# A change to a kernel

A Trainium2 kernel in Tile. Each change is traced through the code before it is run; then its result is given, and at the end why.

## The inputs

From the reference program:

~~~python
D_MODEL = 1024
BATCH = 1
SEQ = 2048
DEPTH = 1
DEC_BATCH = 1
DEC_SEQ = 256
PAST_LEN = 128
MIX_WIDTH = D_MODEL
MLA_HEADS = 8
QK_NOPE_DIM = 64
QK_ROPE_DIM = 32
V_HEAD_DIM = 64
Q_LORA_RANK = 256
KV_LORA_RANK = 128
KV_A_DIM = KV_LORA_RANK + QK_ROPE_DIM
QK_HEAD_DIM = QK_NOPE_DIM + QK_ROPE_DIM
MLA_WIDTH = MLA_HEADS * V_HEAD_DIM
ROPE_THETA = 10000.0
Q_BLOCK = 128
SSD_HEADS = 8
SSD_HEAD_DIM = 64
SSD_WIDTH = SSD_HEADS * SSD_HEAD_DIM
SSD_GROUPS = 2
HEADS_PER_GROUP = SSD_HEADS // SSD_GROUPS
D_STATE = 128
D_CONV = 5
CHUNK = 128
CONV_DIM = SSD_WIDTH + 2 * SSD_GROUPS * D_STATE
D_IN_PROJ = Q_LORA_RANK + KV_A_DIM + SSD_WIDTH + CONV_DIM + 2 * SSD_HEADS
IN_SPLITS = [Q_LORA_RANK,
             Q_LORA_RANK + KV_A_DIM,
             Q_LORA_RANK + KV_A_DIM + SSD_WIDTH,
             Q_LORA_RANK + KV_A_DIM + SSD_WIDTH + CONV_DIM]
D_FF = -(-8 * D_MODEL // (3 * 256)) * 256
EPS = 1e-6
kernel_name = 'hymba_mla_ssd_bidir_encoder'
~~~

The reference program's inputs, by name, type and shape:

~~~text
x_prompt: float32 [1, 2048, 1024]
x_sample: float32 [1, 256, 1024]
attn_norm_g: float32 [1, 1024]
w_in: float32 [1, 1024, 1968]
q_a_norm_g: float32 [1, 256]
w_q_b: float32 [1, 256, 768]
kv_a_norm_g: float32 [1, 128]
w_kv_b: float32 [1, 128, 1024]
conv_w: float32 [1, 5, 1024]
conv_b: float32 [1, 1024]
dt_bias: float32 [1, 2, 8]
a_log: float32 [1, 2, 8]
d_skip: float32 [1, 8]
ssd_norm_g: float32 [1, 512]
attn_out_norm_g: float32 [1, 512]
w_out: float32 [1, 1024, 1024]
ffn_norm_g: float32 [1, 1024]
w_gate: float32 [1, 1024, 2816]
w_up: float32 [1, 1024, 2816]
w_down: float32 [1, 2816, 1024]
final_norm_g: float32 [1024]
~~~

## The kernel

This version passes the check below. Parts that the changes do not touch are left out, as marked.

~~~python
import math
from collections import deque
from contextlib import ExitStack
import numpy as np
import concourse.bass as bass
import concourse.tile as tile
from concourse import mybir
from concourse._compat import with_exitstack
F32 = mybir.dt.float32
F32R = mybir.dt.float32r
I32 = mybir.dt.int32
AF = mybir.ActivationFunctionType
ALU = mybir.AluOpType
AX = mybir.AxisListType
PSUM = bass.MemoryType.PSUM
DRAM = bass.MemoryType.DRAM
P = 128
D = 1024
KD = D // P
NH = 8
NOPE, ROPE, VD = 64, 32, 64
QKD = NOPE + ROPE
QL, KVL = 256, 128
SH, SP, NG, NST = 8, 64, 2, 128
SW = SH * SP
NTAP = 5
CONVD = SW + 2 * NG * NST
FF = 2816
NF = FF // P
EPS = 1e-6
WA = QL + KVL + ROPE + 2 * SH
SCALE = QKD ** -0.5
MAGIC = float(0x5F3759DF)
GRID = 1.5 * 2.0 ** 11
@with_exitstack
def hymba_kernel(ctx: ExitStack, tc: tile.TileContext, io, seqs, dbg=None):
    nc = tc.nc
    T = sum(x.shape[0] for x, _ in seqs)
    NT = T // P
    tile_src, tile_dst, tile_pos, seq_tiles = [], [], [], []
    for x, y in seqs:
        first = len(tile_src)
        n = x.shape[0] // P
        seq_tiles.append((first, n))
        for i in range(n):
            tile_src.append(x[i * P:(i + 1) * P, :])
            tile_dst.append(y[i * P:(i + 1) * P, :])
            tile_pos.append(i)
    def blocks(size):
        out = []
        for first, n in seq_tiles:
            for i in range(0, n, size):
                out.append((first + i, min(size, n - i)))
        return out
    def falling(size):
        return sorted(blocks(size), key=lambda b: ([b[0] < a + n for a, n in seq_tiles].index(True), -b[0]))
    base = ctx.enter_context(tc.tile_pool(name="base", bufs=1))
    mixer = ExitStack()
    const = mixer.enter_context(tc.tile_pool(name="const", bufs=1))
    dram = ctx.enter_context(tc.tile_pool(name="dram", bufs=1, space=DRAM))
    later = []
    def cload(name, shape, src, pool=const, now=False):
        t = pool.tile(shape, F32, name=name)
        later.append(lambda: nc.sync.dma_start(t, src))
        if now:
            later.pop()()
        return t
    ident = cload("ident", [P, P], io["c_mats"][:, 0, :], base, True)
# ... lines 69 to 78 left out
    dtall = const.tile([P, NT, 16], F32, name="dtall")
    d_hT = {t0: dram.tile([P, 2, KD, nt * P], F32, name=f"d_hT{t0}") for t0, nt in blocks(2)}
    d_q = [dram.tile([QKD, 2, T], F32, name=f"d_q{h}") for h in range(NH)]
    d_k = [dram.tile([P, 2, T], F32, name=f"d_k{p}") for p in range(NH // 2)]
    d_kr = dram.tile([ROPE, 2, T], F32, name="d_kr")
    d_v = dram.tile([T, NH, P], F32, name="d_v")
    d_z, d_y, d_C, d_sb = ([dram.tile([P, SW if m != "C" else NG * P], F32, name=f"d_{m}{i}") for i in range(NT)] for m in ("z", "y", "C", "sb"))
    d_cum = dram.tile([3, 2 * NT, SH * (SH + 1) * P], F32, name="d_cum")
    d_off = dram.tile([4, 2 * NT, SH, P], F32, name="d_off")
    d_x2 = [dram.tile([P, D], F32, name=f"d_x2{i}") for i in range(NT)]
    def f(t):
        return t.bitcast(F32)
    def pool(stack, name, bufs, **kw):
        return stack.enter_context(tc.tile_pool(name=name, bufs=bufs, reuse_waits="tile", **kw))
    def mm3(ps, wh, wl, xh, xl, start, stop):
        nc.tensor.matmul(ps, wh, xh, start=start, stop=False)
        nc.tensor.matmul(ps, wh, xl, start=False, stop=False)
        nc.tensor.matmul(ps, wl, xh, start=False, stop=stop)
    def split_w(hi, lo, raw, eng="pool"):
        if eng == "pool":
            nc.gpsimd.tensor_scalar(hi, raw, 1.0, 0.0, op0=ALU.mult, op1=ALU.add)
        elif eng == "act":
            nc.scalar.activation(hi, raw, AF.Copy)
        else:
            nc.vector.tensor_copy(hi, raw)
        nc.vector.tensor_tensor(lo, raw, f(hi), op=ALU.subtract)
    def split_ps(hi, lo, ps, g=None):
        if g is None:
            nc.scalar.activation(hi, ps, AF.Copy)
            nc.vector.tensor_tensor(lo, ps, f(hi), op=ALU.subtract)
        else:
            nc.scalar.activation(hi, ps, AF.Copy, scale=g)
            nc.vector.scalar_tensor_tensor(lo, ps, g, f(hi), op0=ALU.mult, op1=ALU.subtract)
    def rsqrt(pool, ss, n, width, name):
        ms = pool.tile([P, n], F32, name="rs_ms", tag="rs_ms")
        y = pool.tile([P, n], F32, name="rs_y", tag="rs_y")
        u = pool.tile([P, n], F32, name="rs_u", tag="rs_u")
        nc.vector.tensor_scalar(ms, ss, 1.0 / width, EPS, op0=ALU.mult, op1=ALU.add)
        nc.vector.tensor_scalar(y.bitcast(I32), ms.bitcast(I32), -0.5, MAGIC, op0=ALU.mult, op1=ALU.add)
        for _ in range(3):
            nc.vector.scalar_tensor_tensor(u, y, -0.5, y, op0=ALU.mult, op1=ALU.mult)
            nc.vector.tensor_tensor(u, u, ms, op=ALU.mult)
            nc.vector.scalar_tensor_tensor(y, u, 1.5, y, op0=ALU.add, op1=ALU.mult)
        return y
    banks = pool(ctx, "banks", 1, space=PSUM)
    cycles = {"m": ["ma", "mb"], "t": ["ta", "ta", "tb"]}
    def bank(tag):
        if tag in cycles:
            cycles[tag].append(cycles[tag].pop(0))
            tag = cycles[tag][-1]
        return banks.tile([P, 512], F32, name=f"bank_{tag}", tag=tag, bufs={"ma": 2, "mb": 2, "ta": 2, "tb": 1, "o": 1}[tag])
    hpool = ExitStack()
    hp = pool(hpool, "h", 2, side="right")
    with ExitStack() as ph:
        wp = pool(ph, "a_w", 1)
        wp2 = pool(ph, "a_w2", 1)
        sb = pool(ph, "a_sb", 2)
        wa = wp.tile([P, 2, KD, 448], F32R, name="wa")[..., :WA]
        wz = wp.tile([P, 2, KD, SW], F32R, name="wz")
        wq = wp2.tile([P, 2, 2, NH * QKD], F32R, name="wq")
        wk = wp2.tile([P, 2, 2, NH * NOPE], F32R, name="wk")
        n_w = [0]
        def load_w(dst_hi, dst_lo, src, n):
            raw = sb.tile([P, 2, 512], F32, name="raw", tag="kq", bufs=5)
            nc.sync.dma_start(raw[:, :, :n], src)
            n_w[0] += 1
            split_w(dst_hi, dst_lo, raw[:, :, :n], "act" if n_w[0] % 3 == 0 else "pool")
        def x_rows(t0, nt, room=None):
            ss = sb.tile([P, nt], F32, name="ss", tag="ss")
            xs = []
            for i in range(nt):
                xt = sb.tile([P, D], F32, name="xt", tag="xt", bufs=4) if room is None else room[:, i, :]
                nc.sync.dma_start(xt, tile_src[t0 + i])
                xs.append(xt)
                junk = sb.tile([P, D], F32, name="junk", tag="junk", bufs=1)
                nc.scalar.activation(junk, xt, AF.Square, accum_out=ss[:, i:i + 1])
# ... lines 155 to 158 left out
        def x_turn(xs, nt, hT, k):
            n = nt * P
            ps = bank("t")
            for i in range(nt):
                nc.tensor.transpose(ps[:, i * P:(i + 1) * P], xs[i][:, k * P:(k + 1) * P], ident)
            for j, t in enumerate(hT):
                split_ps(t[:, 0, k, :], t[:, 1, k, :], ps[:, j * 256:(j + 1) * 256], g_attn[:, k:k + 1])
        def new_hT(nt):
            return [hp.tile([P, 2, KD, 256], F32R, name="hT", tag="hT") for _ in range(nt // 2)]
        def rope(src, nh, pos, name):
            cs = sb.tile([P, 2, 16], F32, name="cs", tag="cs", bufs=3)
            nc.sync.dma_start(cs, io["c_rope"][pos * P:(pos + 1) * P])
            v = src.rearrange("p h (t r) -> p h t r", t=2)
            a = sb.tile([P, nh, 2, 16], F32, name=f"rope_a{nh}", bufs=1)
            b = sb.tile([P, nh, 2, 16], F32, name=f"rope_b{nh}", bufs=1)
            cosb = cs[:, 0:1, :].rearrange("p o (t r) -> p o t r", t=1).to_broadcast([P, nh, 2, 16])
            sinb = cs[:, 1:2, :].rearrange("p o (t r) -> p o t r", t=1).to_broadcast([P, nh, 2, 16])
            nc.gpsimd.tensor_tensor(a, v, cosb, op=ALU.mult)
            nc.gpsimd.tensor_tensor(b, v, sinb, op=ALU.mult)
            nc.gpsimd.tensor_tensor(v[:, :, 0, :], a[:, :, 0, :], b[:, :, 1, :], op=ALU.subtract)
            nc.gpsimd.tensor_tensor(v[:, :, 1, :], a[:, :, 1, :], b[:, :, 0, :], op=ALU.add)
        def latent(t0, i, hT, ssl):
# ... lines 181 to 184 left out
            lat = sb.tile([P, WA], F32, name="lat", tag="lat", bufs=4)
            nc.scalar.activation(lat, ps[:, :WA], AF.Copy)
            junk2 = sb.tile([P, QL], F32, name="junk2", tag="junk2", bufs=1)
# ... lines 188 to 192 left out
        def gate(t0, i, hT):
            hT, c = hT[i // 2], slice(i % 2 * P, (i % 2 + 1) * P)
            ps = bank("m")
            for k in range(KD):
                mm3(ps, hT[:, 0, k, c], hT[:, 1, k, c], wz[:, 0, k, :], wz[:, 1, k, :], k == 0, k == KD - 1)
            z = sb.tile([P, SW], F32, name="z", tag="z")
            nc.scalar.activation(z, ps, AF.Silu)
            nc.sync.dma_start(d_z[t0 + i], z)
        def latent_turn(t0, nt, lats, ssl):
# ... lines 202 to 207 left out
            lT = sb.tile([P, 2, 3, 512], F32R, name="lT", tag="lT", bufs=1)
# ... lines 209 to 216 left out
            krs = sb.tile([P, 2, 512], F32R, name="kq", tag="kq", bufs=5)[:ROPE]
# ... lines 218 to 220 left out
        def keys(t0, nt, lT, p):
            n = nt * P
            ps = bank("m")
            c = slice(p * P, (p + 1) * P)
            mm3(ps[:, :n], wk[:, 0, 0, c], wk[:, 1, 0, c], lT[:, 0, 2, :n], lT[:, 1, 2, :n], True, True)
            ks = sb.tile([P, 2, 512], F32R, name="kq", tag="kq", bufs=5)
            split_ps(ks[:, 0, :n], ks[:, 1, :n], ps[:, :n])
            nc.sync.dma_start(d_k[p][:, :, t0 * P:t0 * P + n], f(ks)[:, :, :n])
        def vals(t0, i, lT):
            c = slice(i * P, (i + 1) * P)
            ps = bank("m")
            mm3(ps, lT[:, 0, 2, c], lT[:, 1, 2, c], wk[:, 0, 1, :], wk[:, 1, 1, :], True, True)
            vs = sb.tile([P, NH, 2, VD], F32R, name="vs", tag="vs")
            psv = ps.rearrange("p (h d) -> p h d", h=NH)
            split_ps(vs[:, :, 0, :], vs[:, :, 1, :], psv)
            nc.sync.dma_start(d_v[(t0 + i) * P:(t0 + i + 1) * P], f(vs).rearrange("p h t d -> p h (t d)"))
        def queries(t0, i, lT, qs):
            c = slice(i * P, (i + 1) * P)
            q = sb.tile([P, NH, QKD], F32, name="q", tag="q", bufs=4)
            for j in range(2):
                ps = bank("m")
                s = slice(j * 384, (j + 1) * 384)
                for k in range(2):
                    mm3(ps[:, :384], lT[:, 0, k, c], lT[:, 1, k, c], wq[:, 0, k, s], wq[:, 1, k, s], k == 0, k == 1)
                nc.scalar.activation(q[:, j * 4:(j + 1) * 4, :], ps[:, :384].rearrange("p (h d) -> p h d", h=4), AF.Copy, scale=SCALE)
            rope(q[:, :, NOPE:], NH, tile_pos[t0 + i], "q")
            qs[i] = q
        def query_turn(t0, nt, qs, h):
            n = nt * P
            ps = bank("t")
            for i in range(nt):
                nc.tensor.transpose(ps[:QKD, i * P:(i + 1) * P], qs[i][:, h, :], ident)
            qst = sb.tile([P, 2, 512], F32R, name="kq", tag="kq", bufs=5)[:QKD]
            split_ps(qst[:, 0, :n], qst[:, 1, :n], ps[:QKD, :n])
            nc.sync.dma_start(d_q[h][:, :, t0 * P:t0 * P + n], f(qst)[:, :, :n])
        def load_pair(w, src, n, k):
            load_w(w[:, 0, k:k + 2, :], w[:, 1, k:k + 2, :], src[:, k:k + 2, :], n)
        def load_rest():
            for k in range(0, KD, 2):
                load_pair(wz, io["w_z"], SW, k)
            load_w(wk[:, 0], wk[:, 1], io["w_kv"], 512)
            for j in range(2):
                s = slice(j * 384, (j + 1) * 384)
                load_w(wq[:, 0, :, s], wq[:, 1, :, s], io["w_q"][:, :, s], 384)
        bl = blocks(4)[::-1]
        with tc.manual_schedule(engines={mybir.EngineType.DVE}):
            room = sb.tile([P, 3, D], F32, name="room", tag="lT", bufs=1) if bl[0][1] < 4 else None
            xs, hT = x_rows(*bl[0], room), new_hT(bl[0][1])
            for k in range(0, KD, 2):
                load_pair(wa, io["w_a"], WA, k)
                x_turn(xs, bl[0][1], hT, k)
                x_turn(xs, bl[0][1], hT, k + 1)
        load_rest()
        for job in later:
            job()
        todo = deque()
        for b, (t0, nt) in enumerate(bl):
            n = nt * P
            if b == 1:
                nc.sync.dma_start(d_cum.rearrange("q g x -> (q g) x"), io["c_zero"])
            nxt = bl[b + 1] if b + 1 < len(bl) else None
            ssl = sb.tile([P, 2, nt], F32, name="ssl", tag="ssl")
            lats = []
            for i in range(nt):
                lats.append(latent(t0, i, hT, ssl))
                for _ in range(4 if i else 0):
                    if todo:
                        todo.popleft()()
            while todo:
                todo.popleft()()
            if nxt:
                for j, t in enumerate(hT):
                    nc.sync.dma_start(d_hT[t0 + 2 * j], f(t))
                xs = x_rows(*nxt)
            gates = deque(lambda i=i: gate(t0, i, hT) for i in range(nt))
            for i in range(nt // 2 if b else nt):
                gates.popleft()()
            lT = latent_turn(t0, nt, lats, ssl)
            qs = {}
            work = [lambda i=i: queries(t0, i, lT, qs) for i in range(nt)]
            work += [lambda p=p: keys(t0, nt, lT, p) for p in range(NH // 2)]
            work += [lambda i=i: vals(t0, i, lT) for i in range(nt)]
            if nxt:
                while gates:
                    gates.popleft()()
                hT = new_hT(nxt[1])
                turns = [lambda k=k: x_turn(xs, nxt[1], hT, k) for k in range(KD)]
            else:
                turns = []
                work[nt + 2:nt + 2] = gates
            for i, job in enumerate(work):
                job()
                if i < len(turns):
                    turns[i]()
            for job in turns[len(work):]:
                job()
            todo.extend(lambda h=h, t0=t0, nt=nt, qs=qs: query_turn(t0, nt, qs, h) for h in range(NH))
        while todo:
            todo.popleft()()
    dpool = pool(mixer, "decays", 1)
    dfs, dtd, dec, dts, coarse, fine, off = (dpool.tile([P, 2, NT, SH], F32, name=m) for m in ("dfs", "dtd", "dec", "dts", "coarse", "fine", "off"))
    dsplit = dpool.tile([P, 2, NT, SH], F32, name="dsplit")
    with ExitStack() as ph:
        wp0 = pool(ph, "b_w0", 1)
        st = pool(ph, "b_st", 2)
        wp = pool(ph, "b_w", 1)
        wx = [(wp if j else wp0).tile([P, 2, KD, P], F32R, name=f"wx{j}") for j in range(4)]
        with ExitStack() as inner:
            sb = pool(inner, "t_sb", 1)
            def tmp(name):
                return sb.tile([P, NT, 16], F32, name=name)
            def bc(row):
                return row.rearrange("p (o h) -> p o h", o=1).to_broadcast([P, NT, 16])
            av = sb.tile([P, 16], F32, name="av")
            nc.scalar.activation(av, alog, AF.Exp)
            nc.vector.tensor_scalar(av, av, -1.0, None, op0=ALU.mult)
            u, e, s, s2, w = (tmp(f"sp{i}") for i in range(5))
            nc.vector.tensor_tensor(u, dtall, bc(dtb), op=ALU.add)
            nc.vector.tensor_scalar(e, u, -1.0, None, op0=ALU.mult)
            nc.vector.tensor_tensor(e, e, u, op=ALU.min)
            nc.scalar.activation(e, e, AF.Exp)
            nc.vector.tensor_scalar(s, e, 2.0, None, op0=ALU.add)
            nc.vector.reciprocal(s, s)
            nc.vector.tensor_tensor(s, s, e, op=ALU.mult)
            nc.vector.tensor_tensor(s2, s, s, op=ALU.mult)
            nc.vector.tensor_scalar(w, s2, 2.0 / 17, None, op0=ALU.mult)
            for c in (15, 13, 11, 9, 7, 5, 3):
                nc.vector.scalar_tensor_tensor(w, w, 2.0 / c, s2, op0=ALU.add, op1=ALU.mult)
            nc.vector.scalar_tensor_tensor(w, w, 2.0, s, op0=ALU.add, op1=ALU.mult)
            nc.vector.scalar_tensor_tensor(u, u, 0.0, w, op0=ALU.max, op1=ALU.add)
            da = e
            nc.vector.tensor_tensor(da, u, bc(av), op=ALU.mult)
            for d in range(2):
                nc.vector.tensor_copy(dts[:, d], u[:, :, d * SH:(d + 1) * SH])
                nc.vector.tensor_copy(dsplit[:, d], da[:, :, d * SH:(d + 1) * SH])
            nc.vector.tensor_scalar(coarse, dsplit, GRID, None, op0=ALU.add)
            nc.vector.tensor_scalar(coarse, coarse, -GRID, None, op0=ALU.add)
            nc.vector.tensor_tensor(fine, dsplit, coarse, op=ALU.subtract)
            nc.vector.tensor_scalar(off, dts, 1e-37, None, op0=ALU.max)
            nc.scalar.activation(off, off, AF.Ln)
        wp2 = pool(ph, "b_w2", 1)
        wx += [wp2.tile([P, 2, KD, P], F32R, name=f"wx{j}") for j in range(4, KD)]
        mp = pool(ph, "b_m", 1)
        sb = pool(ph, "b_sb", 2)
        BT = 2
        bl = blocks(BT)
        n = BT * P
        starts = {a for a, _ in seq_tiles}
        X, Y, H = {}, {}, {}
        def load_h(b):
            t0, nt = bl[b]
            H[b] = hp.tile([P, 2, KD, n], F32R, name="hT", tag="hT")
            nc.sync.dma_start(f(H[b]), d_hT[t0])
        H.update(enumerate(hT))
        for j in range(KD):
            raw = st.tile([P, KD, P], F32, name="rawx", tag="rawx")
            nc.sync.dma_start(raw, io["w_x"][:, j])
            c = slice(j * P, (j + 1) * P)
            split_w(wx[j][:, 0], wx[j][:, 1], raw, "pool" if j % 2 else "act")
        def proj(b, j):
            if j == 0:
                X[b] = sb.tile([P, KD, n + 4], F32, name="X", tag="X", bufs=3)
            ps = bank("ma").rearrange("p (j n) -> p j n", j=2)
            for jj in range(2):
                c = slice((j + jj) * P, (j + jj + 1) * P)
                for k in range(KD):
                    mm3(ps[:, jj, :], wx[j + jj][:, 0, k, :], wx[j + jj][:, 1, k, :], H[b][:, 0, k, :], H[b][:, 1, k, :], k == 0, k == KD - 1)
            nc.scalar.activation(X[b][:, j:j + 2, 2:n + 2], ps, AF.Copy)
        def last(b):
            return b + 1 == len(bl) or bl[b + 1][0] in starts
        def halo(b, j):
            c = slice(j, j + 2)
            if bl[b][0] in starts:
                nc.gpsimd.memset(X[b][:, c, 0:2], 0.0)
            else:
                nc.scalar.activation(X[b][:, c, 0:2], X[b - 1][:, c, n:n + 2], AF.Copy)
                nc.scalar.activation(X[b - 1][:, c, n + 2:n + 4], X[b][:, c, 2:4], AF.Copy)
            if last(b):
                nc.gpsimd.memset(X[b][:, c, n + 2:n + 4], 0.0)
        def conv(b, j):
            t0, nt = bl[b]
            if j == 0:
                Y[b] = sb.tile([P, KD, n], F32, name="Y", tag="Y")
            x, y = X[b], Y[b]
            for j in (j, j + 1):
                nc.scalar.activation(y[:, j, :], x[:, j, 0:n], AF.Identity, bias=cb[:, j:j + 1], scale=cw[:, j, 0:1])
                for t in range(1, NTAP):
                    nc.vector.scalar_tensor_tensor(y[:, j, :], x[:, j, t:t + n], cw[:, j, t:t + 1], y[:, j, :], op0=ALU.mult, op1=ALU.add)
            if j == KD - 1:
                nc.scalar.activation(y, y, AF.Silu)
                for i in range(nt):
                    nc.sync.dma_start(d_C[t0 + i].rearrange("p (g t) -> p g t", g=NG), y[:, 6:8, i * P:(i + 1) * P])
        state = {"s": None}
        def hb(a, d, c):
            return a[:, d, c, :].rearrange("p (h o) -> p h o", o=1).to_broadcast([P, SH, SP])
        fix = {}
        identr = mp.tile([P, P], F32R, name="identr")
        nc.vector.tensor_copy(identr, ident)
        never = mp.tile([P, 2, P], F32R, name="never")
        for d, m in enumerate((m_gt, m_lt)):
            nc.vector.tensor_scalar(never[:, d], m, -2.0 ** 100, None, op0=ALU.mult)
        for d in range(2):
            r = mp.tile([P, SH, P], F32R, name=f"rows{d}")
            o = mp.tile([P, P], F32R, name=f"offs{d}")
            raw = sb.tile([P, SH + 1, P], F32, name="rk", tag="Y")
            nc.sync.dma_start(raw, io["c_rk"].rearrange("k (h l) -> k h l", l=P))
            nc.vector.tensor_copy(o, raw[:, 0])
            nc.vector.tensor_copy(r, raw[:, 1:])
            fix[d] = r, o
        def load_rows(c):
            for d in range(2):
                r, o = fix[d]
                for q in range(3):
                    at = (0, 8, 32)[q]
                    nc.sync.dma_start(f(r)[at:at + SH], d_cum[q, d * NT + c, :SH * SH * P].rearrange("(h x l) -> h x l", h=SH, l=P))
                for q in range(4):
                    at = (16, 24, 40, 48)[q]
                    nc.sync.dma_start(f(o)[at:at + SH], d_off[q, d * NT + c])
        def decays(c, even):
            w = []
            for d in range(2):
                r, o = fix[d]
                if d:
                    e = sb.tile([P, SH, P], F32, name="e1", tag="e1", bufs=1)
                elif even:
                    e = sb.tile([P, SH, P], F32, name="e0", tag="e0", bufs=2)
                else:
                    e = st.tile([P, SH, P], F32, name="e0", tag="rawx")
                for hh in range(2):
                    s = slice(hh * 4, hh * 4 + 4)
                    pd = bank("ta").rearrange("p (h l) -> p h l", h=4)
                    nc.tensor.matmul(pd, o, r[:, s, :], start=True, stop=False)
                    nc.tensor.matmul(pd, identr, never[:, d:d + 1, :].to_broadcast([P, 4, P]), start=False, stop=True)
                    nc.scalar.activation(e[:, s, :], pd, AF.Exp)
                w.append(e)
            nc.vector.tensor_tensor(w[0], w[0], w[1], op=ALU.add)
            return w[0]
        def cum_rows():
            d_diag = d_cum.rearrange("q (t r) (h x) -> q (r h) t x", t=3, h=SH)[..., :P]
            for src, qc, qo in ((coarse, (0, 1), (0, 1)), (fine, (2,), ()), (off, (), (2, 3))):
                flat = src.rearrange("p d c h -> p (d c h)")
                ps = bank("mb")[:96, :384]
                for t in range(3):
                    nc.tensor.transpose(ps[:, t * P:(t + 1) * P], flat[:, t * 96:(t + 1) * 96], ident)
                part = sb.tile([96, 2, 3, P], F32R, name="part", tag="Y")
                flatp = part.rearrange("p q t l -> p q (t l)")
                nc.scalar.activation(flatp[:, 0], ps, AF.Copy)
                if src is not fine:
                    nc.vector.tensor_tensor(flatp[:, 1], ps, f(flatp)[:, 0], op=ALU.subtract)
                for i, q in enumerate(qc):
                    nc.sync.dma_start(d_diag[q], f(part)[:, i])
                for i, q in enumerate(qo):
                    nc.sync.dma_start(d_off[q].rearrange("(t r) h l -> (r h) t l", t=3), f(part)[:, i])
        def turn(c, y):
            ps = bank("mb")
            for j in range(4):
                nc.tensor.transpose(ps[:, j * P:(j + 1) * P], y[:, j, :], ident)
            xs = sb.tile([P, SW], F32, name="xs", tag="xs")
# ... lines 479 to 483 left out
            bt = sb.tile([P, SW], F32, name="bt", tag="bt")
            nc.scalar.activation(bt, ps, AF.Copy)
            xv = xs.rearrange("p (h d) -> p h d", h=SH)
            yo = sb.tile([P, SH, SP], F32, name="yo", tag="yo")
            nc.gpsimd.tensor_tensor(yo, xv, dskip.rearrange("p (h o) -> p h o", o=1).to_broadcast([P, SH, SP]), op=ALU.mult)
            xd = []
            for d in range(2):
                t = sb.tile([P, SH, SP], F32, name=f"xd{d}", tag=f"xd{d}", bufs=1)
                nc.gpsimd.tensor_tensor(t, xv, hb(dtd, d, c), op=ALU.mult)
                xd.append(t.rearrange("p h d -> p (h d)"))
            return xs, bt, yo, xd
        def scan(c, y, w, xs, bt, yo, xd):
# ... lines 496 to 501 left out
            if old is not None:
# ... lines 503 to 506 left out
                to = mp.tile([P, SH, SP], F32, name="to", tag="to")
                nc.vector.tensor_tensor(to, po.rearrange("p (h d) -> p h d", h=SH), hb(dfs, 0, c), op=ALU.mult)
                nc.gpsimd.tensor_tensor(yo, yo, to, op=ALU.add)
            for d in range(2):
                po = bank("tb")
                for g in range(NG):
                    s = slice(g * 256, (g + 1) * 256)
                    nc.tensor.matmul(po[:, s], bt[:, g * P:(g + 1) * P], xd[d][:, s], start=True, stop=True)
                ns = sb.tile([P, SW], F32, name=f"ns{d}", tag=f"ns{d}")
                if d == 0 and old is not None:
                    nc.gpsimd.tensor_tensor(ns.rearrange("p (h d) -> p h d", h=SH), old.rearrange("p (h d) -> p h d", h=SH), hb(dec, 0, c), op=ALU.mult)
                    nc.vector.tensor_tensor(ns, po, ns, op=ALU.add)
                else:
                    nc.scalar.activation(ns, po, AF.Copy)
                if d == 0:
                    state["s"] = ns
                else:
                    nc.sync.dma_start(d_sb[c], ns)
            psy = bank("o")
            for h in range(SH):
                nc.tensor.matmul(psy[:, h * SP:(h + 1) * SP], w[:, h, :], xs[:, h * SP:(h + 1) * SP], start=True, stop=True)
            nc.vector.tensor_tensor(yo, psy.rearrange("p (h d) -> p h d", h=SH), yo, op=ALU.add)
            nc.sync.dma_start(d_y[c], yo.rearrange("p h d -> p (h d)"))
        def decay_sums():
            for d, (m1, m2) in enumerate(((m_le, m_gt), (m_ge, m_lt))):
                for m, dst in ((m1, dfs), (m2, dtd), (m_one, dec)):
                    ps = bank("mb")[:, :NT * SH]
                    nc.tensor.matmul(ps, m, dsplit[:, d].rearrange("p c h -> p (c h)"), start=True, stop=True)
                    nc.scalar.activation(dst[:, d], ps.rearrange("p (c h) -> p c h", h=SH), AF.Exp)
                nc.vector.tensor_tensor(dtd[:, d], dtd[:, d], dts[:, d], op=ALU.mult)
                for t in (coarse, fine):
                    ps = bank("mb")[:, :NT * SH]
                    nc.tensor.matmul(ps, m1, t[:, d].rearrange("p c h -> p (c h)"), start=True, stop=True)
                    nc.vector.tensor_copy(t[:, d], ps.rearrange("p (c h) -> p c h", h=SH))
                nc.vector.tensor_tensor(off[:, d], off[:, d], fine[:, d], op=ALU.subtract)
            cum_rows()
            load_rows(bl[0][0])
        nb = len(bl)
        decay = {}
        for b in range(nb + 2):
            parts = {}
            if 0 <= b - 2 < nb:
                t0, nt = bl[b - 2]
                ys = [Y[b - 2][:, :, i * P:(i + 1) * P] for i in range(nt)]
            else:
                nt, ys = 0, []
            if b + 1 < nb and b + 1 not in H:
                load_h(b + 1)
            for u in range(4):
                if b < nb:
                    proj(b, 2 * u)
                    halo(b, 2 * u)
                    if b and not last(b - 1):
                        conv(b - 1, 2 * u)
                    if last(b):
                        conv(b, 2 * u)
                i, part = divmod(u, 2)
                if i < nt:
                    if part == 0:
                        parts[i] = (decay[t0 + i],) + turn(t0 + i, ys[i])
                    else:
                        scan(t0 + i, ys[i], *parts.pop(i))
                if part and 0 <= b - 1 < nb:
                    c = bl[b - 1][0] + i
                    decay[c] = decays(c, b % 2 == 0)
                    if c + 1 < NT:
                        load_rows(c + 1)
            if b == 0:
                decay_sums()
    hpool.close()
    op = pool(ctx, "e_o", 4, side="right")
    mpool = pool(mixer, "mla", 1)
    mla = {}
    for t0, nt in blocks(4):
        t = mpool.tile([P, nt, SW], F32, name=f"mla{t0}")
        mla.update({t0 + i: t[:, i:i + 1, :] for i in range(nt)})
        mla[t0, nt] = t
    HF = NF // 2
    d_B = {m: dram.tile([P, HF, 512], F32, name=f"d_B{m}") for m in (4, 5, 6, 7)}
    def block_sums():
        for j in range(HF):
            top, low = (op.tile([P, D], F32, name="o", tag="o") for _ in range(2))
            nc.sync.dma_start(top, io["w_down"][j])
            nc.sync.dma_start(low, io["w_down"][j + HF])
            yield
            b11, b12, b21, b22 = top[:, :512], top[:, 512:], low[:, :512], low[:, 512:]
            for m, out, x, y in ((5, b11, b12, b11), (7, b12, b22, b12), (6, b22, b22, b11), (4, b21, b21, b22)):
                nc.gpsimd.tensor_tensor(out, x, y, op=ALU.subtract)
                yield
                nc.sync.dma_start(d_B[m][:, j], out)
    with ExitStack() as ph:
        kvs = [pool(ph, "c_kv0", 1)]
        qp = pool(ph, "c_q", 2)
        lp = pool(ph, "c_l", 2)
        sb = pool(ph, "c_sb", 2)
        kvs.append(pool(ph, "c_kv1", 1))
        turn, prod, late, held, tail, count = deque(), deque(), deque(), deque(), deque(), [0]
        LAG = 4
        def step(hold=False):
            more = bool(turn)
            if turn:
                held.append(turn.popleft()())
                if not hold:
                    release()
            while len(prod) > LAG or (prod and not more):
                prod.popleft()()
                if not more:
                    break
            if late and late[0][0] <= count[0]:
                late.popleft()[1]()
            count[0] += 1
        def release():
            while held:
                held.popleft()()
        def load_head(h):
            kv = kvs[h % 2]
            k = kv.tile([QKD, 2, T], F32R, name="k", tag="k")
            nc.sync.dma_start(f(k)[:NOPE], d_k[h // 2][(h % 2) * NOPE:(h % 2 + 1) * NOPE])
            nc.sync.dma_start(f(k)[NOPE:], d_kr)
            v = kv.tile([P, NT, P], F32R, name="v", tag="v")
            nc.sync.dma_start(f(v), d_v[:, h, :].rearrange("(t p) d -> p t d", p=P))
            return k, v
        def block(h, k, v, t0, nt, s0, sn):
            n = nt * P
            first = count[0] == 0
            chunks = [(a, min(4, sn - a)) for a in range(0, sn, 4)]
            nch = len(chunks)
            q = qp.tile([QKD, 2, 512], F32R, name="q", tag="q")
            nc.sync.dma_start(f(q)[:, :, :n], d_q[h][:, :, t0 * P:t0 * P + n])
            rs = sb.tile([P, 4, nch], F32, name="rs", tag="rs", bufs=4)
            pr = {}
            def score(i, j, mx):
                a, m = chunks[j]
                c = slice(i * P, (i + 1) * P)
                if first and i % 2 and j < 3:
                    ps = bank("t")
                else:
                    ps = bank("m")
                kk = slice((s0 + a) * P, (s0 + a + m) * P)
                mm3(ps[:, :m * P], q[:, 0, c], q[:, 1, c], k[:, 0, kk], k[:, 1, kk], True, True)
                nc.vector.tensor_reduce(mx[:, j:j + 1], ps[:, :m * P], axis=AX.X, op=ALU.max, negate=nch == 1)
                return ps
            def weight(i, j, ps, bias):
                m = chunks[j][1]
                if sn > 2:
                    e = sb.tile([P, 512], F32, name="pr", tag="pr", bufs=20)
                else:
                    e = sb.tile([P, 256], F32, name="pr1", tag="pr1", bufs=2)
                nc.scalar.activation(e[:, :m * P], ps[:, :m * P], AF.Exp, bias=bias, accum_out=rs[:, i, j:j + 1])
                pr[i, j] = e
            for i in range(nt):
                mx = sb.tile([P, 5], F32, name="mx", tag="mx", bufs=4)
                pss = []
                for j in range(nch):
                    pss.append(score(i, j, mx))
                    if j == min(1, nch - 1):
                        release()
                        while tail:
                            tail.popleft()()
                    if 2 <= j < nch - 1 or j == 2 == nch - 1:
                        step()
                if nch == 1:
                    step()
                    weight(i, 0, pss[0], mx[:, 0:1])
                    step()
                    continue
                nc.vector.tensor_reduce(mx[:, nch:nch + 1], mx[:, :nch], axis=AX.X, op=ALU.max, negate=True)
                bias = mx[:, nch:nch + 1]
                for j in range(nch - 1):
                    if j < 2:
                        step()
                    weight(i, j, pss[j], bias)
                tail.append(lambda i=i, ps=pss[-1], bias=bias: weight(i, nch - 1, ps, bias))
                step(hold=True)
            po = [None]
            def turned(kt):
                ps = bank("t")
                for i in range(nt):
                    nc.tensor.transpose(ps[:, i * P:(i + 1) * P], pr[i, kt // 4][:, kt % 4 * P:(kt % 4 + 1) * P], ident)
                pT = lp.tile([P, 2, 512], F32R, name="pT", tag="pT", bufs=6)
                prod.append(lambda: product(kt, pT))
                return lambda: split_ps(pT[:, 0, :n], pT[:, 1, :n], ps[:, :n])
            def product(kt, pT):
                if kt == 0:
                    po[0] = bank("o")
                nc.tensor.matmul(po[0][:, :n], v[:, s0 + kt, :], pT[:, 0, :n], start=kt == 0, stop=False)
                nc.tensor.matmul(po[0][:, :n], v[:, s0 + kt, :], pT[:, 1, :n], start=False, stop=kt == sn - 1)
                if kt == sn - 1:
                    finish()
            def finish():
                ot = lp.tile([P, 512], F32, name="ot", tag="ot")
                nc.scalar.activation(ot[:, :n], po[0][:, :n], AF.Copy)
                late.append((count[0] + 2, lambda: turned_back(ot)))
            def turned_back(ot):
                ri = sb.tile([P, 4, 1], F32, name="ri", tag="ri")
                if nch > 1:
                    nc.vector.tensor_reduce(ri[:, :nt], rs[:, :nt], axis=AX.X, op=ALU.add)
                    nc.vector.reciprocal(ri[:, :nt], ri[:, :nt])
                else:
                    nc.vector.reciprocal(ri[:, :nt], rs[:, :nt])
                ps = bank("t").rearrange("p (i t d) -> p i t d", i=4, t=2)
                for i in range(nt):
                    nc.tensor.transpose(ps[:, i], ot[:, i * P:(i + 1) * P], ident)
                lo = sb.tile([P, 4, VD], F32, name="lo", tag="lo", bufs=1)
                nc.scalar.activation(lo[:, :nt], ps[:, :nt, 1, :], AF.Copy)
                nc.vector.tensor_tensor(lo[:, :nt], ps[:, :nt, 0, :], lo[:, :nt], op=ALU.add)
                nc.gpsimd.tensor_tensor(mla[t0, nt][:, :, h * VD:(h + 1) * VD], lo[:, :nt], ri[:, :nt].to_broadcast([P, nt, VD]), op=ALU.mult)
            for kt in range(sn):
                turn.append(lambda kt=kt: turned(kt))
        work = [(h, s0 + o, min(4, sn - o), s0, sn) for h in range(NH) for s0, sn in seq_tiles for o in range(0, sn, 4)]
        heads = {}
        def next_block():
            h, *rest = work.pop(0)
            if h not in heads:
                heads[h] = load_head(h)
            block(h, *heads[h], *rest)
        next_block()
        sums = block_sums()
        with tc.manual_schedule(engines={mybir.EngineType.PE, mybir.EngineType.Activation, mybir.EngineType.DVE, mybir.EngineType.Pool}):
            while work:
                next_block()
                for _ in range(2):
                    next(sums, None)
            for _ in sums:
                pass
            while tail:
                tail.popleft()()
            while turn or prod or late:
                step()
    G = 3
    W = G * P
    assert NT % (2 * G) == 0
    order = [c for c, _ in falling(1)]
    parts = [(order[i:i + G], order[i + G:i + 2 * G]) for i in range(0, NT, 2 * G)]
    hbs = [pool(ctx, "e_hb0", 1, side="right")]
    H, first_xs = {}, {}
    def columns_of(s, half, xs):
        h = hbs[half].tile([P, KD, W], F32, name=f"hB{half}", tag="hB")
        for k in range(KD):
            ps = bank(("tb", "o")[k % 2])
            for i in range(G):
                nc.tensor.transpose(ps[:, i * P:(i + 1) * P], xs[i][:, k * P:(k + 1) * P], ident)
            nc.scalar.activation(h[:, k, :], ps[:, :W], AF.Copy, scale=g_ffn[:, k:k + 1])
        H[s, half] = h
    with ExitStack() as ph:
        sb = pool(ph, "d_sb", 2)
        wp = pool(ph, "d_w", 1)
        mp = pool(ph, "d_m", 2)
        wo = [wp.tile([P, 2, D], F32R, name=f"wo{k}") for k in range(KD)]
        def load_wo(k):
            raw = op.tile([P, D], F32, name="o", tag="o")
            nc.sync.dma_start(raw, io["w_out"][:, k, :])
            split_w(wo[k][:, 0], wo[k][:, 1], raw, "pool" if k % 2 else "act")
        grow = wp.tile([P, D], F32, name="grow")
        nc.sync.dma_start(grow, io["mix_g"].to_broadcast([P, D]))
        ends = {a + m - 1 for a, m in seq_tiles}
        bst = {}
        def hb(a, c):
            return a[:, 1, c, :].rearrange("p (h o) -> p h o", o=1).to_broadcast([P, SH, SP])
        def heads(a):
            return a.rearrange("p (h d) -> p h d", h=SH)
        def gather(c):
            y = sb.tile([P, SW], F32, name="y2", tag="y2", bufs=4)
            z = sb.tile([P, SW], F32, name="z2", tag="z2")
            sc = sb.tile([P, SW], F32, name="sc", tag="sc", bufs=3)
            nc.sync.dma_start(y, d_y[c])
            nc.sync.dma_start(z, d_z[c])
            nc.sync.dma_start(sc, d_sb[c])
            if c not in ends:
                ct = sb.tile([P, NG, P], F32, name="ct", tag="ct")
                nc.sync.dma_start(ct, d_C[c].rearrange("p (g t) -> p g t", g=NG))
                old = bst["s"]
                ns = sb.tile([P, SW], F32, name="nsb", tag="nsb")
# ... lines 780 to 786 left out
                to = sb.tile([P, SW], F32, name="to2", tag="to2")
# ... lines 788 to 792 left out
            ss = sb.tile([P, 2], F32, name="ss2", tag="ss2")
            junk = sb.tile([P, SW], F32, name="junk3", tag="to2")
# ... lines 795 to 800 left out
        def turned(c, y):
            mT = mp.tile([P, 2, KD, P], F32R, name="mT", tag="mT", bufs=3)
            for part, src in enumerate((mla[c][:, 0, :], y)):
                ps = bank("t").rearrange("p (k n) -> p k n", k=4)
                for k in range(4):
                    nc.tensor.transpose(ps[:, k, :], src[:, k * P:(k + 1) * P], ident)
                split_ps(mT[:, 0, part * 4:part * 4 + 4, :], mT[:, 1, part * 4:part * 4 + 4, :], ps)
            return mT
        def project(c, mT):
            xt = mp.tile([P, D], F32, name="xr", tag="xr")
# ... lines 811 to 818 left out
            if c in order[:2 * G]:
                xn = op.tile([P, D], F32, name="o", tag="o")
                ss = sb.tile([P, 1], F32, name="ss5", tag="ss5")
# ... lines 822 to 825 left out
            if c == order[G]:
                columns_of(0, 0, [first_xs.pop(t) for t in order[:G]])
        ys, mTs = {}, {}
        WO = {2: range(KD)}
        for i in range(NT + 3):
# ... lines 831 to 834 left out
            if 0 <= i - 2 < NT:
                mTs[i - 2] = turned(order[i - 2], ys.pop(i - 2))
            if 0 <= i - 3 < NT:
                project(order[i - 3], mTs.pop(i - 3))
    mixer.close()
    HK = KD // 2
    hbs.append(pool(ctx, "e_hb1", 1, side="right"))
    MS = (1, 2, 6, 5, 3, 7, 4)
    d_A = {(m, s): dram.tile([P, HF, G, P], F32, name=f"d_A{m}_{s}") for m in MS for s in range(len(parts))}
    with ExitStack() as ph:
# ... lines 845 to 850 left out
        sb = pool(ph, "e_sb", 2)
        def normed(tiles):
            xs = []
            for c in tiles:
                if c in first_xs:
                    xs.append(first_xs.pop(c))
                    continue
                xt = op.tile([P, D], F32, name="o", tag="o")
                nc.sync.dma_start(xt, d_x2[c])
                ss = sb.tile([P, 3], F32, name="ss3", tag="ss3")
                for half in range(2):
                    junk = tp.tile([P, 512], F32, name="junk4", tag="S1")
# ... lines 863 to 865 left out
                nc.vector.tensor_scalar(xt, xt, r[:, 0:1], None, op0=ALU.mult)
                xs.append(xt)
            return xs
        def turned(s, half):
            columns_of(s, half, normed(parts[s][half]))
        def split(dst, src):
            nc.scalar.activation(dst[:, 0], src, AF.Copy)
            nc.vector.tensor_tensor(dst[:, 1], src, f(dst)[:, 0], op=ALU.subtract)
        U = {}
        def tokens(s, m):
# ... lines 876 to 895 left out
            U[s, m] = (u1 if m == 1 else up).tile([P, 2, HK, W], F32R, name=f"U{m}", tag=f"U{m}")
            split(U[s, m], src)
        raws, ws = {}, {}
        def weights(s, j, m, u):
            if m == 1:
                raw = rp.tile([P, 2, KD, P], F32, name="rawf", tag="rawf")
# ... lines 902 to 907 left out
            elif m == 2:
                src = a12
                s1 = tp.tile([P, HK, P], F32, name="S1", tag="S1")
# ... lines 911 to 925 left out
            w = wp.tile([P, 2, HK, P], F32R, name="ws", tag="ws")
            split(w, src)
            ws[s, j, m, u] = w
        def product(ps, s, j, m, u, more):
            w, x = ws.pop((s, j, m, u)), U[s, m]
            for k in range(HK):
                for n, (a, b) in enumerate(((0, 0), (0, 1), (1, 0))):
                    nc.tensor.matmul(ps[:, :W], w[:, a, k, :], x[:, b, k, :], start=k + n == 0 and not more, stop=k == HK - 1 and n == 2, skip_group_check=more)
        X, Z, V, C = {}, {}, {}, {}
        def new(name, bufs=1):
            return gp.tile([P, W], F32, name=name, tag=name, bufs=bufs)
        def taken(name, u, ps):
            C[name, u] = new(f"{name}{u}", 1 + u)
            nc.scalar.activation(C[name, u], ps[:, :W], AF.Copy)
        def closed(name, u, ps):
            c = C[name, u]
            nc.vector.tensor_tensor(c, ps[:, :W], c, op=ALU.add)
            if u == 0:
                nc.scalar.activation(c, c, AF.Silu)
            else:
                nc.vector.tensor_tensor(c, c, C[name, 0], op=ALU.mult)
        def out(s, j, m, t):
            nc.sync.dma_start(d_A[m, s][:, j], t.rearrange("p (g t) -> p g t", g=G))
        def group(s, j, m, u):
            if m == 1:
                X[u] = bank(("ma", "mb")[u])
                product(X[u], s, j, m, u, False)
                taken("c11", u, X[u])
            elif m == 2:
                Z[u] = bank(("tb", "o")[u])
                product(Z[u], s, j, m, u, False)
                closed("c11", u, Z[u])
            elif m == 6:
                product(X[u], s, j, m, u, True)
                taken("c21", u, X[u])
            elif m == 5:
                product(X[u], s, j, m, u, True)
                taken("c22", u, X[u])
            elif m == 3:
                product(X[u], s, j, m, u, True)
# ... lines 966 to 988 left out
        AHEAD = 7
# ... lines 990 to 1007 left out
    with ExitStack() as ph:
        rp = pool(ph, "f_raw", 4)
        ap = pool(ph, "f_a", 2)
        pool(ph, "f_pad", 1).tile([P, 16], F32, name="pad")
# ... lines 1012 to 1014 left out
        sb = pool(ph, "f_sb", 2)
        gf = gp.tile([P, D], F32, name="gf")
        nc.sync.dma_start(gf, io["final_norm_g"].to_broadcast([P, D]))
        acc = {}
        B = {1: (0, 0), 2: (1, 0), 3: (1, 1)}
        def columns(m, j):
            raw = rp.tile([P, 512], F32, name="rawd", tag="rawd")
            if m in B:
                i, half = B[m]
                nc.sync.dma_start(raw, io["w_down"][j + i * HF, :, half * 512:(half + 1) * 512])
            else:
                nc.sync.dma_start(raw, d_B[m][:, j])
            w = wp.tile([P, 2, 512], F32R, name="wd", tag="wd")
            nc.scalar.activation(w[:, 0], raw, AF.Copy)
            nc.vector.tensor_tensor(w[:, 1], raw, f(w)[:, 0], op=ALU.subtract)
            return w
        n_a = [0]
        def operand(m, s, t):
            raw = ap.tile([P, HF, P], F32, name="rawa", tag="rawa")
            nc.sync.dma_start(raw, d_A[m, s][:, :, t])
            n_a[0] += 1
            a = hbs[n_a[0] % 2].tile([P, 2, HF, P], F32R, name="as", tag="hB")
            nc.scalar.activation(a[:, 0], raw, AF.Copy)
            nc.vector.tensor_tensor(a[:, 1], raw, f(a)[:, 0], op=ALU.subtract)
            return a
        def finish(c, y):
            junk = gp.tile([P, D], F32, name="junk5", tag="junk5")
            sst = sb.tile([P, 1], F32, name="sst", tag="sst")
            nc.scalar.activation(junk, y, AF.Square, accum_out=sst)
            r = rsqrt(sb, sst, 1, D, "o")
            nc.vector.scalar_tensor_tensor(y, y, r, gf, op0=ALU.mult, op1=ALU.mult)
            nc.sync.dma_start(tile_dst[c], y)
        def add(out, ps, x):
            nc.vector.tensor_tensor(out, ps, x, op=ALU.add)
        L, R = slice(0, 512), slice(512, 1024)
        AHEAD = 5
# ... lines 1051 to 1053 left out
        def prepare(m, upto):
            while len(cols[m]) < upto:
                cols[m].append(columns(m, len(cols[m])))
        prepare(1, AHEAD)
        ahead = operand(*work[0])
        for i, (m, s, t) in enumerate(work):
# ... lines 1060 to 1069 left out
            if m == 1:
                for c in (lo[t], hi[t]):
                    acc[c] = cp.tile([P, D], F32, name=f"acc{c}", tag=f"acc{c}")
# ... lines 1073 to 1082 left out
            elif m == 3:
                add(y0[:, R], ps, y0[:, R])
                for c in (hi[t], lo[t]):
                    xt = op.tile([P, D], F32, name="o", tag="o")
# ... lines 1087 to 1094 left out
def layout(inputs):
# ... lines 1096 to 1098 left out
    def kp(w):
        k = w.shape[0] // P
        return w.reshape(k, P, -1).transpose(1, 0, 2)
# ... lines 1102 to 1113 left out
    def cols(g):
        return g.reshape(-1, P).T
# ... lines 1116 to 1130 left out
    rk[:16, :P] = rk[32:40, :P] = 1.0
    for q, at in enumerate((16, 24, 40, 48)):
        rk[at:at + SH, P:] = np.repeat(np.eye(SH), P, axis=1) * (1.0 if q > 1 else -1.0)
    out["c_rk"] = rk
    out["c_zero"] = np.zeros((6 * (a["x_prompt"].shape[1] + a["x_sample"].shape[1]) // P, SH * (SH + 1) * P), np.float32)
    out["c_rope"] = np.stack([np.cos(ang), np.sin(ang)], axis=1).astype(np.float32)
    return {n: np.ascontiguousarray(v) for n, v in out.items()}
def build(arrays, dbg=None):
    import concourse.bacc as bacc
    nc = bacc.Bacc("TRN2", target_bir_lowering=False, num_devices=1)
    aps = {n: nc.dram_tensor(n, v.shape, mybir.dt.from_np(v.dtype), kind="ExternalInput").ap() for n, v in arrays.items()}
    outs = [nc.dram_tensor(f"y{i}", arrays[f"x{i}"].shape, F32, kind="ExternalOutput").ap() for i in range(2)]
    with tile.TileContext(nc, schedule_with_timeline_sim=True) as tc:
        hymba_kernel(tc, aps, [(aps[f"x{i}"], outs[i]) for i in range(2)], dbg)
    return nc
def kernel(**inputs):
    from concourse.bass_utils import run_bass_kernel_spmd
    arrays = layout(inputs)
    nc = build(arrays)
    r = run_bass_kernel_spmd(nc, [arrays], core_ids=[0])
    return tuple(r.results[0][f"y{i}"][None] for i in range(2))
~~~

## The check

Each version is built for the chip and then run in the instruction-level simulator with its race detector on. The run must end, and the outputs must be finite and agree with the reference within bounds. A version can fail by a data race, a semaphore race, a deadlock, NaN or inf, wrong values, a read of memory that it has not written, or a refusal by the build. The simulator fills memory that was never written with NaN and refuses most reads of bytes that still belong to an earlier tile. Tile gives a tile its slot at its first write; tiles of one tag take their slots in the order in which the code first writes them, while other ready work may be reordered; a deadlock over slots is found when the kernel is built.

## Change 1, to the kernel above

~~~diff
--- before.py
+++ after.py
@@ -360,6 +360,7 @@
             nc.scalar.activation(off, off, AF.Ln)
         wp2 = pool(ph, "b_w2", 1)
         wx += [wp2.tile([P, 2, KD, P], F32R, name=f"wx{j}") for j in range(4, KD)]
+        xp = pool(ph, "b_x", 3)
         mp = pool(ph, "b_m", 1)
         sb = pool(ph, "b_sb", 2)
         BT = 2
@@ -379,7 +380,7 @@
             split_w(wx[j][:, 0], wx[j][:, 1], raw, "pool" if j % 2 else "act")
         def proj(b, j):
             if j == 0:
-                X[b] = sb.tile([P, KD, n + 4], F32, name="X", tag="X", bufs=3)
+                X[b] = xp.tile([P, KD, n + 4], F32, name="X", tag="X")
             ps = bank("ma").rearrange("p (j n) -> p j n", j=2)
             for jj in range(2):
                 c = slice((j + jj) * P, (j + jj + 1) * P)
@@ -597,6 +598,8 @@
     with ExitStack() as ph:
         kvs = [pool(ph, "c_kv0", 1)]
         qp = pool(ph, "c_q", 2)
+        prs = [pool(ph, "c_p0", 12), pool(ph, "c_p1", 8)]
+        n_pr = [0]
         lp = pool(ph, "c_l", 2)
         sb = pool(ph, "c_sb", 2)
         kvs.append(pool(ph, "c_kv1", 1))
@@ -649,7 +652,8 @@
             def weight(i, j, ps, bias):
                 m = chunks[j][1]
                 if sn > 2:
-                    e = sb.tile([P, 512], F32, name="pr", tag="pr", bufs=20)
+                    e = prs[n_pr[0] % 20 >= 12].tile([P, 512], F32, name="pr", tag="pr")
+                    n_pr[0] += 1
                 else:
                     e = sb.tile([P, 256], F32, name="pr1", tag="pr1", bufs=2)
                 nc.scalar.activation(e[:, :m * P], ps[:, :m * P], AF.Exp, bias=bias, accum_out=rs[:, i, j:j + 1])
~~~

### Trace

1. Hunks.
- New pool `b_x`, 3 bufs, opened between `b_w2` and `b_m`.
- `X[b]` moves from `b_sb` (tag X, bufs=3) to `xp`, tag X, shape unchanged.
- New pools `c_p0` (12) and `c_p1` (8) between `c_q` and `c_l`, with counter `n_pr`.
- `e` for `sn > 2` moves from one 20-slot tag `pr` to `prs[...]`, chosen by `n_pr[0] % 20 >= 12`.
No instruction, PSUM bank or semaphore is added or removed.

2. X slot count. `pool(ph, "b_x", 3)` passes `bufs=3`, and the tile call gives no override, so there are 3 slots as before. Each is 8·260·4 = 8320 B per partition, 24960 B in all, and `b_sb` shrinks by that amount. Liveness: `proj(b, 0)` first writes X[b]; `halo(b+1)` reads `X[b - 1][:, c, n:n + 2]` and writes its right halo; `conv(b - 1, ...)` in trip b+1 is the last reader of X[b]. X[3] takes X[0]'s slot in trip 3, two trips after that last read. For the last block, b=8, `halo` memsets both edges and `conv(b)` runs in the same trip.

3. Can the first X write land on bytes an earlier pool still uses? `b_x` now sits directly after `wp2`, on space once held by phase A pools. It comes from the same helper, `tile_pool(name=name, bufs=bufs, reuse_waits="tile", **kw)`, so it takes the same reuse waits as `b_sb`. What that option tracks internally, the Trainium skill does not say. Every byte conv reads has a writer under the name X[b]: columns 2:258 by `nc.scalar.activation(X[b][:, j:j + 2, 2:n + 2], ps, AF.Copy)`, columns 0:2 and 258:260 by `halo`.

4. Index legality. `prs[bool]` indexes a Python list with 0 or 1. `n_pr` is defined in the `with` body before `block`, and `weight` mutates it through the list. The short sequence has sn = 2, takes `pr1`, and leaves the counter alone.

5. Tile numbering. For sn = 16: nch = 4, nt = 4, so 16 `pr` tiles per block, 4 long blocks per head, 512 tiles in all. Tile k goes to `c_p0` if k%20 < 12, otherwise `c_p1`. Block 0: tiles 0–11 in p0, 12–15 in p1. Block 1: 16–19 in p1, 20–31 in p0. Block 2: 32–39 in p1, 40–47 in p0. The last tile, 511, has residue 11 and goes to p0. Within p0, the twelfth predecessor of tile 20 is tile 0; within p1, the eighth predecessor of tile 32 is tile 12. In strict rotation tile k reuses the slot of tile k−20, as in the single 20-slot tag.

6. If slots come from a free list, can one pool run dry while the other has room, and deadlock? Order of allocation: `weight(i, j)` for j<3 is called in row i; (i,3) is deferred by `tail.append` and runs in the next row after score j=1. Tile (i,j) is therefore number 4i+j of its block. Its last reader is `turned(kt)` with `pr[i, kt // 4]`, so chunk j of the previous block is freed after kt = 4j+3.

7. Steps per row: one at `2 <= j < nch - 1` (j=2), two in the weight loop before j=0 and j=1, one `step(hold=True)`. That gives 4 per row and 16 per block, matching `range(sn)`. Cumulative turns of the previous block traced before each weight:
- (0,0): 2; (0,1), (0,2): 3; (0,3): 4.
- (1,0): 6; (1,1), (1,2): 7; (1,3): 8.
- (2,0): 10; (2,1), (2,2): 11; (2,3): 12.
- (3,0): 14; (3,1), (3,2): 15; (3,3): 16.

8. Need under k−20. New tile m = 4i+j waits for previous-block tile m−4, which is (i−1, j), freed after 4j+4 turns. Row 0 waits on row 3 of the block two back, fully turned already. Row 1: (1,0) needs 4 and has 6. (1,1) needs 8 and has 7: in strict rotation it would wait on a transpose traced later, and (1,2) needs 12. Strict rotation in the passing kernel would demand the same, so either slots are taken from whichever is free, or the wait is satisfiable. Both must be tested.

9. Satisfiable? Under `tc.manual_schedule` PE, ACT and DVE follow traced order. Turn 12 on PE comes after the row 2 scores, which take `bank("m")` slots (4 in all) freed only by row 1's Exp, including (1,2). Strict rotation would cycle, so the passing kernel uses a free list. Its live count at (1,2): previous chunks 1–3 (12) plus 7 new = 19 ≤ 20.

10. Free list per pool, block 1. Block 0 holds p0: rows 0–2 (12 tiles), p1: row 3 (4 tiles). Block 1 row 0 (tiles 16–19) fills p1 to 8. Row 1 (tiles 20–23) goes to p0. After 4 turns, chunk 0 is free: tiles 0, 4, 8 in p0 and tile 12 in p1. Tiles 20, 21, 22 take the three p0 slots. Tile 23, (1,3), has 8 turns and finds 1, 5, 9 free. Tiles 24, 25 take the rest; tile 26, (2,2), has 11 turns. p0 then holds 2, 3, 6, 7, 10, 11 and 20–25: 12 of 12. The free slots 12 and 13 lie in p1.

11. Does tile 26's wait close? It needs turn 12 (kt=11), issued by row 2's `step(hold=True)` right after. Before it on PE stand only scores, turns and products. It needs a `bank("t")` slot, freed by `split_ps` of earlier turns, all released before weight (2,2) since those steps had `hold=False`. Those splits need `pT` slots, freed by products traced earlier with LAG 4 under bufs=6. The transposes of kt=11 read only block 0 tiles. PE runs turn 12 without ACT, and tile 26 proceeds after a stall.

12. Blocks 2–4 by residue. Block 2: p1 holds 16–19, takes 32–35, then 36 (16 freed), but tile 37, (1,1), has 7 turns and needs 17 free at turn 8: p1 holds 17, 18, 19, 32–36, full. Turn 8 follows at once and closes it as in step 11. Tile 38, (1,2), needs 18, freed at turn 12. Turn 12 stands on PE behind row 2's scores; score (2,2) reuses the `m` slot of score (1,2), which weight (1,2) must first read. That is a cycle.

13. Forecast. X is unchanged in count and writers. Tile 38 waits for turn 12, which waits behind a score needing the bank tile 38's Exp frees. With fixed engine orders this holds on every schedule, and the build should find a slot deadlock.

Verdict before the run: it deadlocks (chance of passing: 7 in 100).

### Result

The version deadlocked.

~~~text
DeadlockException: Deadlock detected!
Tile k_9762 (needed by I-9763, InstDMACopy from kernel.py::627) is waiting for a slot of tag 'k' (without tag= or offset=, a tile's tag is its name) of pool 'c_kv0' (bufs=1); all of that tag's slots are held by k_7412.
Tile v_9765 (needed by I-9766, InstDMACopy from kernel.py::630) is waiting for a slot of tag 'v' (without tag= or offset=, a tile's tag is its name) of pool 'c_kv0' (bufs=1); all of that tag's slots are held by v_7415.
Tile k_11030 (needed by I-11031, InstDMACopy from kernel.py::627) is waiting for a slot of tag 'k' (without tag= or offset=, a tile's tag is its name) of pool 'c_kv1' (bufs=1); all of that tag's slots are held by k_8494.
Tile v_11033 (needed by I-11034, InstDMACopy from kernel.py::630) is waiting for a slot of tag 'v' (without tag= or offset=, a tile's tag is its name) of pool 'c_kv1' (bufs=1); all of that tag's slots are held by v_8497.
Tile q_8426 (needed by I-8427, InstDMACopy from kernel.py::638) is waiting for a slot of tag 'q' (without tag= or offset=, a tile's tag is its name) of pool 'c_q' (bufs=2); all of that tag's slots are held by q_7819, q_8121.
Tile pr_7967 (needed by I-7968, InstActivation from kernel.py::659) is waiting for a slot of tag 'pr' (without tag= or offset=, a tile's tag is its name) of pool 'c_p1' (bufs=8); all of that tag's slots are held by pr_7595, pr_7616, pr_7868, pr_7880, pr_7882, pr_7907, pr_7953, pr_7965.
Tile bank_ma_7992 (needed by I-7993, InstMatmult from kernel.py::94) is waiting for a slot of tag 'ma' of pool 'banks' (bufs=2); all of that tag's slots are held by bank_ma_7909, bank_ma_7978.
Tile o_9083 (needed by I-9085, InstDMACopy from kernel.py::591) is waiting for a slot of tag 'o' (without tag= or offset=, a tile's tag is its name) of pool 'e_o' (bufs=4); all of that tag's slots are held by o_7815, o_8422, o_8423, o_9082.
If the tiles on a line above must be live at the same time, raise bufs= for their tag or give some of them another tag.
[cut]
~~~

## Trying a fix

Step 12 found it. `pr_7967` is tile 38; the eight holders in `c_p1` are old tiles 18 and 19 (`pr_7595`, `pr_7616`) and six new ones. `bank_ma_7992` waits for a bank that tile 38's Exp frees. The choice must follow traced frees, not residues.

~~~diff
--- before.py
+++ after.py
@@ -600,5 +600,5 @@
         qp = pool(ph, "c_q", 2)
         prs = [pool(ph, "c_p0", 12), pool(ph, "c_p1", 8)]
-        n_pr = [0]
+        room = [12, 8]
         lp = pool(ph, "c_l", 2)
         sb = pool(ph, "c_sb", 2)
@@ -638,5 +638,5 @@
             nc.sync.dma_start(f(q)[:, :, :n], d_q[h][:, :, t0 * P:t0 * P + n])
             rs = sb.tile([P, 4, nch], F32, name="rs", tag="rs", bufs=4)
-            pr = {}
+            pr, home = {}, {}
             def score(i, j, mx):
                 a, m = chunks[j]
@@ -653,6 +653,8 @@
                 m = chunks[j][1]
                 if sn > 2:
-                    e = prs[n_pr[0] % 20 >= 12].tile([P, 512], F32, name="pr", tag="pr")
-                    n_pr[0] += 1
+                    g = 0 if room[0] else 1
+                    room[g] -= 1
+                    home[i, j] = g
+                    e = prs[g].tile([P, 512], F32, name="pr", tag="pr")
                 else:
                     e = sb.tile([P, 256], F32, name="pr1", tag="pr1", bufs=2)
@@ -688,4 +690,6 @@
                 for i in range(nt):
                     nc.tensor.transpose(ps[:, i * P:(i + 1) * P], pr[i, kt // 4][:, kt % 4 * P:(kt % 4 + 1) * P], ident)
+                    if home and (kt % 4 == 3 or kt == sn - 1):
+                        room[home[i, kt // 4]] += 1
                 pT = lp.tile([P, 2, 512], F32R, name="pT", tag="pT", bufs=6)
                 prod.append(lambda: product(kt, pT))
~~~

At most 19 of 20 tiles have an untraced reader, so one pool always has room, and each new tile waits only for transposes traced before it. That removes the cycle. The short block uses `pr1`, leaves `home` empty and returns nothing. Slot counts and space totals stay those of the change. What remains is a fault the deadlock hid, in the moved pools' bytes or in later phases. Chance of passing: 89 in 100.

The patched version passed the check.

The run confirms that choosing the pool by `room` removes the slot cycle; the patched version was not run on a chip. The patch cures the fault for the check. Both `pr` pools keep their 12 and 8 slots and `b_x` stays; only the fixed rotation by `n_pr` is given up. The term `kt == sn - 1` adds nothing where sn is 16. The printed lines also choose a pool by a counter in `hbs[n_a[0] % 2]` in `operand`; neither the change nor the patch touches it, and the kernel passes with it.

## Why change 1 failed

The build's message gives the rule: a tile waits while all slots of its own tag in its own pool are held, whatever another pool has free. The original had the same scores and order, but one 20-slot tag and at most 19 live tiles. The Trainium skill ("PSUM — Partial Sum Buffer") states that ScalarE's queue is strictly first-in first-out and matmuls run in program order.

On a chip. The build stops while the instructions are being ordered, so no program exists and nothing reaches a chip.

The trace in hindsight. The forecast was right, and step 12 decided it. One count is off without effect: step 10 has row 0 of block 1 fill `c_p1` to 8, but by step 7 turn 4 has freed tile 12 before tile 19 is written, so 7 are live.

Step 9 inferred free-slot allocation from the passing kernel; the message settles it, since strict rotation would have stopped at tile 22 in `c_p0`, a block earlier. Steps 10 and 11 skipped tiles 27–31, where tile 29 also finds `c_p0` full until turn 16; the message shows that block 1 got through. Step 3 rested on unknown behaviour of `reuse_waits`; the patched version keeps `b_x` and passed, which clears it in the simulator only.

To carry over. When one tag's slots are split over several pools by a fixed counter, count live tiles per pool at each allocation, because tiles freed in another order than written can fill one pool while the total fits. For each full pool, check whether the freeing instruction stands, in the fixed engine order, behind one that needs the waiting tile's instruction.
